# A change to a kernel

A Trainium2 kernel in raw Bass. Each change is traced through the code before it is run; then its result is given, and at the end why.

## The inputs

From the reference program:

~~~python
D_MODEL = 1024
BATCH = 1
SEQ = 128
DEPTH = 2
DEC_BATCH = 1
DEC_SEQ = 256
PAST_LEN = 128
GRID_W = 64
N_HEAD_A = 4
HD_A = 64
DV_A = 2 * HD_A
WIDTH_A = N_HEAD_A * DV_A
N_HEAD_B = 4
DK_B = 128
DV_B = 128
WIDTH_B = N_HEAD_B * DV_B
N_HEAD_C = 8
N_KV_C = 2
HD_C = 64
WIDTH_C = N_HEAD_C * HD_C
N_BRANCH = 3
D_FF = 2816
CHUNK = 64
Q_BLOCK = 128
ROPE_THETA = 10000.0
EPS = 1e-6
COL_SIZES = (
    N_HEAD_A * 2 * HD_A, N_HEAD_A * 2 * HD_A, WIDTH_A,
    N_HEAD_B * DK_B, WIDTH_B, N_HEAD_B * DK_B, N_HEAD_B * DK_B, WIDTH_B,
    WIDTH_C, N_KV_C * HD_C, N_KV_C * HD_C,
    N_BRANCH * D_MODEL,
)
COL_SPLITS = tuple(int(s) for s in np.cumsum(COL_SIZES)[:-1])
D_IN = int(sum(COL_SIZES))
kernel_name = 'hybrid_diffusion_prefix_trunk_step'
_drawn_inputs = setup_inputs
def setup_inputs(seed: int = 0) -> dict:
    key = jax.random.key(seed)
    ks = jax.random.split(key, 32)
    nrm = jax.random.normal
    f32 = jnp.float32
    d = D_MODEL
    return {
        'x_prompt': nrm(ks[0], (BATCH, SEQ, d), f32),
        'x_sample': nrm(ks[1], (DEC_BATCH, DEC_SEQ, d), f32),
        'c': nrm(ks[2], (DEC_BATCH, d), f32),
        'cache_a_k': nrm(ks[3], (DEC_BATCH, DEPTH, PAST_LEN, N_HEAD_A, 2 * HD_A), f32),
        'cache_a_v': nrm(ks[4], (DEC_BATCH, DEPTH, PAST_LEN, N_HEAD_A, DV_A), f32),
        'state_hgrn': nrm(ks[5], (DEC_BATCH, DEPTH, 2, N_HEAD_B, DK_B, DV_B), f32),
        'cache_c_k': nrm(ks[6], (DEC_BATCH, DEPTH, PAST_LEN, N_KV_C, HD_C), f32),
        'cache_c_v': nrm(ks[7], (DEC_BATCH, DEPTH, PAST_LEN, N_KV_C, HD_C), f32),
        'c_ctx': nrm(ks[8], (d,), f32),
        'ada_w': nrm(ks[9], (DEPTH, d, 9 * d), f32) * d ** -0.5,
        'ada_b': 0.02 * nrm(ks[10], (DEPTH, 9 * d), f32),
        'norm_pre': 1.0 + 0.05 * nrm(ks[11], (DEPTH, 3, d), f32),
        'norm_post': 1.0 + 0.05 * nrm(ks[12], (DEPTH, 3, d), f32),
        'ffn_gate': nrm(ks[13], (DEPTH, 2, d, D_FF), f32) * d ** -0.5,
        'ffn_up': nrm(ks[14], (DEPTH, 2, d, D_FF), f32) * d ** -0.5,
        'ffn_down': nrm(ks[15], (DEPTH, 2, D_FF, d), f32) * D_FF ** -0.5,
        'w_in': nrm(ks[16], (DEPTH, d, D_IN), f32) * d ** -0.5,
        'diff_lambda': 0.1 * nrm(ks[17], (DEPTH, 4, HD_A), f32),
        'diff_subln': 1.0 + 0.05 * nrm(ks[18], (DEPTH, DV_A), f32),
        'hgrn_lb': 0.5 * nrm(ks[19], (2, DEPTH, N_HEAD_B * DK_B), f32),
        'hgrn_gnorm': 1.0 + 0.05 * nrm(ks[20], (DEPTH, DV_B), f32),
        'gqa_qnorm': 1.0 + 0.05 * nrm(ks[21], (DEPTH, HD_C), f32),
        'gqa_knorm': 1.0 + 0.05 * nrm(ks[22], (DEPTH, HD_C), f32),
        'w_branch_a': nrm(ks[23], (DEPTH, WIDTH_A, d), f32) * WIDTH_A ** -0.5,
        'w_branch_b': nrm(ks[24], (DEPTH, WIDTH_B, d), f32) * WIDTH_B ** -0.5,
        'w_branch_c': nrm(ks[25], (DEPTH, WIDTH_C, d), f32) * WIDTH_C ** -0.5,
        'w_out': nrm(ks[26], (DEPTH, d, d), f32) * d ** -0.5,
    }
def setup_inputs(seed=0):
    import zlib
    import numpy as np
    out = dict(_drawn_inputs(seed))
    spreads = {}
    factors = {'state_hgrn': 8.0, 'gqa_qnorm': 8.0}
    for name, (base, spread) in spreads.items():
        noise = np.random.default_rng([zlib.crc32(name.encode()), seed]).standard_normal(out[name].shape)
        drawn = base * np.exp(spread * noise) if base else spread * noise
        out[name] = __import__('jax').numpy.asarray(drawn.astype(out[name].dtype))
    for name, factor in factors.items():
        out[name] = (out[name] * factor).astype(out[name].dtype)
    return out
~~~

## The kernel

This version passes the check below. Parts that the changes do not touch are left out, as marked.

~~~python
from collections import namedtuple
from contextlib import ExitStack
import math
import numpy as np
import concourse.bass as bass
from concourse import mybir
D, SEQ, LAT, DEPTH, PAST = 1024, 128, 256, 2, 128
T = SEQ + LAT
NB = T // 128
KT = D // 128
FF = 2816
FT = FF // 128
HA, HB, HC, KVC = 4, 4, 8, 2
# ... lines 14 to 19 left out
RAW, SPLIT, HOLD, GAP = 4, 4, 18, 22
AQ, AK, AV, BQ, BI, BFF, BFB, BG, CQ, CK, CV = 0, 4, 8, 12, 16, 20, 24, 28, 32, 36, 37
P_TILES = 38
# ... lines 23 to 26 left out
C_ID, C_ONE, C_HEAD, C_SWAP, C_LAM, C_DUP, C_COS, C_SIN, C_N = 0, 128, 256, 384, 512, 516, 772, 1028, 1284
Unit = namedtuple("Unit", "kind nk width src dest k0 first last rhs tag n raw raw_turn split split_turn")
class Seen:
# ... lines 30 to 33 left out
    def next(self, key, count=1):
        self.n[key] = self.n.get(key, 0) + count
        return self.n[key]
    def value(self, key, back=0):
        return self.n.get(key, 0) - back
def build(nc, io, out):
    f32, f32r, u8 = mybir.dt.float32, mybir.dt.float32r, mybir.dt.uint8
    ALU, ACT, AX = mybir.AluOpType, mybir.ActivationFunctionType, mybir.AxisListType
    MUL, ADD, SUB = ALU.mult, ALU.add, ALU.subtract
# ... lines 43 to 54 left out
    R = o
# ... lines 56 to 58 left out
    proj, r = at("proj", [128, P_TILES, T], f32, R)
# ... lines 60 to 85 left out
    silu, o = at("silu", [128, 2, T], f32, o)
    prod, o = at("prod", [128, 4, T], f32, o)
# ... lines 88 to 166 left out
    mG, o = at("mG", [128, KT, 2], f32, o)
# ... lines 168 to 180 left out
    ends, o = at("ends", [128, 2, HB * NB], f32, o)
# ... lines 182 to 184 left out
    y_sum, o = at("y_sum", [128, T], f32, o)
# ... lines 186 to 191 left out
    ident, ones = con[:, C_ID:C_ID + 128], con[:, C_ONE:C_ONE + 128]
    head_ones, swap = con[:, C_HEAD:C_HEAD + 128], con[:, C_SWAP:C_SWAP + 128]
    with ExitStack() as ctx:
        def pb(name, shape):
            return ctx.enter_context(nc.psum_tensor(name, shape, f32))
        X = [pb("X0", [128, 2, 512]), pb("X1", [128, 2, 512])]
        Ab = pb("Ab", [128, 512])
        S5, S6, S7 = pb("S5", [128, 512]), pb("S6", [128, 512]), pb("S7", [128, 512])
        G = [Ab, S7, S5, S6]
        MOD = [Ab, S7]
        SPREAD = (S6[:, 0:T], S5[:, 0:T])
        def sem(name):
            return ctx.enter_context(nc.semaphore(name))
        loaded = [sem(f"loaded{s}") for s in range(RAW + HOLD)]
        hi_ready = [sem(f"hi_ready{s}") for s in range(SPLIT)]
        lo_ready = [sem(f"lo_ready{s}") for s in range(SPLIT)]
        unit_done = [sem(f"unit_done{s}") for s in range(SPLIT)]
# ... lines 209 to 215 stand in the diff
                 "o_sq_ready o_sum_ready o_root_ready br_ready br_hi_ready split_ready "
                 "c_sq_ready c_sum_ready c_raw_ready c_root_ready a_ln_ready c_norm_done dup_ready dup_copied "
                 "rec_gate_ready f_ready logf_ready diag_in lev_free dec_ready exp_ready lev_ready lev_prod lev_taken "
                 "st_in st_exp q_dec_ready k_dec_ready kn_ready kn_copied st_ready st_taken o_ready o_taken bg_ready "
                 "sig_ready acc_ready mg_ready y_turned y_out_ready rows_out_ready tok_ready tok_root stored_a stored_c stored_s stored_y s_in_s ctx_c_in v_ready c_keys_ready").split()
        S = {n: sem(n) for n in names}
# ... lines 222 to 227 left out
        def weight(w, L, r0, nk, col, width, f=None):
            v = w[ds(L, 1), r0:r0 + nk * 128, ds(col, width)] if f is None else \
                w[ds(L, 1), f, r0:r0 + nk * 128, ds(col, width)]
            return v.rearrange("l (k p) c -> p (l k) c", p=128)
        def halves(L, w, col, dest, rhs, tag, tiles=KT, f=None):
            return [Unit("w", min(4, tiles - k0), 256, weight(io[w], L, k0 * 128, min(4, tiles - k0), col, 256, f), dest, k0,
                         k0 == 0, k0 + 4 >= tiles, rhs, tag, 0, 0, 0, 0, 0) for k0 in range(0, tiles, 4)]
        def ada(L, m0, m1):
            return [Unit("ada", 1, 1024, weight(io["ada_w"], L, k * 128, 1, m * 1024, 1024), 0, k, k == 0, k == KT - 1, "c", m,
                         0, 0, 0, 0, 0) for m in range(m0, m1) for k in range(KT)]
        def tile(L, col, tag):
            return Unit("w", KT, 128, weight(io["w_in"], L, 0, KT, col, 128), 0, 0, True, True, "h", tag, 0, 0, 0, 0, 0)
        def branch(L, b, i):
# ... lines 241 to 250 stand in the diff
        def up_units(L, f):
            u = []
            for i in range(11):
                u += halves(L, "ffn_gate", i * 256, 0, "h", ("gate", i), f=f) + halves(L, "ffn_up", i * 256, 1, "h", ("up", i), f=f)
            return u
        def down_units(L, f):
# ... lines 257 to 260 left out
        def proj_units(L):
            u = []
            for j in range(6):
                u += halves(L, "w_in", j * 256, j % 2, "h", ("proj", j))
            return u
# ... lines 266 to 274 left out
        def out_units(L):
            u = []
            for j in range(4):
                u += halves(L, "w_out", j * 256, j % 2, "mg", ("y", j))
            return u
        AFTER_C = 32
# ... lines 281 to 296 stand in the diff
        ALL, TILE_OF, tiles = [], {}, 0
        BANK, TURN, turns = [], [], [0] * 4
        ALL = []
        for name, units in PHASES.items():
            for j, u in enumerate(units):
                if u.kind == "w":
                    u = u._replace(n=len(W), split=len(W) % SPLIT, split_turn=len(W) // SPLIT)
                else:
                    u = u._replace(n=len(ALL) - len(W), raw=-1)
                if name[1] in ("fill", "merge"):
                    u = u._replace(dest=tiles)
                    for m in range(u.width // 128):
                        TILE_OF[name[0], u.tag[0], u.tag[1] * (u.width // 128) + m] = tiles + m
                        bank = (tiles + m) % 2 if name[1] == "fill" and j < AFTER_C else (tiles + m) % 4
                        BANK.append(bank)
# ... lines 312 to 321 left out
        for name, units in PHASES.items():
# ... lines 323 to 325 left out
            last = [u for u in PHASES[L, ("up0", "fill", "up1")[n]] if u.kind == "w"][-1]
            y_units = [u for u in PHASES[L, ("down0", "out", "down1")[n]] if u.kind == "w"]
            if n == 1:
                READERS[name] = [last] * 9 + [y_units[1]] * 9
                behind = [last.n + 4 + j for j in range(9)] + [last.n + 14 + j // 3 for j in range(9)]
            else:
                READERS[name] = [last] * 11 + [y_units[18 + i] for i in (1, 1, 1, 1, 2, 2, 3)]
                behind = [last.n + 8 + j for j in range(11)]
# ... lines 334 to 383 left out
        def _(sp):
            seen = Seen()
            def stream(n0, n1):
                for u in ALL[n0:n1]:
                    if u.raw >= RAW:
                        reader = READERS[u.raw_turn][u.raw - RAW]
                        sp.wait_ge(unit_done[reader.split], reader.split_turn + 1)
                    elif u.raw_turn:
                        before = RING[u.raw_turn * RAW + u.raw - RAW]
                        if before.kind == "w":
                            sp.wait_ge(lo_ready[before.split], before.split_turn + 1)
                        else:
                            sp.wait_ge(S["ada_used"], before.n + 1)
                    sp.dma_start(raw_of(u).rearrange("p (k c) -> p k c", c=u.width), u.src).then_inc(loaded[u.raw], 16)
# ... lines 398 to 419 left out
        def _(pool):
            seen = Seen()
            def lows(upto):
                for u in W[seen.value("low"):min(upto, len(W))]:
# ... lines 424 to 426 left out
                    for part in (slice(0, half), slice(half, 2 * half)):
                        ins = nc.gpsimd.tensor_tensor(slot(w_lo, u)[:, part], raw_of(u)[:, part], slot(w_hi, u)[:, part], SUB)
# ... lines 429 to 432 left out
            def rec_decays():
                pool.wait_ge(S["diag_in"], seen.next("diag_in"))
                for n, (l, half) in enumerate(ITEMS):
                    par, b = LEVELS[l], LEVELS[l] // 2
                    for d in range(2 if l else 0):
                        src = (b_f, b_b)[d][:, half * 768:half * 768 + 768].rearrange("p (n c) -> p n c", c=par)
                        dst = dec[d][:, :].rearrange("p (n c) -> p n c", c=par)
# ... lines 440 to 459 left out
        def _(pe):
# ... lines 461 to 475 left out
            def gemm(u):
# ... lines 477 to 484 left out
                mm.then_inc(unit_done[u.split], 1)
# ... lines 486 to 493 left out
            def ada_unit(u):
                if u.raw < 0:
                    pe.wait_ge(loaded[RAW + u.n], 16)
                else:
                    pe.wait_ge(loaded[u.raw], 16 * (u.raw_turn + 1 + (RAW <= u.raw < RAW + 16)))
                g = u.n // KT
                if u.first and g >= 2:
                    pe.wait_ge(S["ada_copied"], g - 1)
                w = raw_of(u).rearrange("p (t q c) -> p q t c", q=4, c=32)
                for q in range(4):
                    mm = nc.tensor.matmul(MOD[g % 2][32 * q:32 * q + 32, 0:256].rearrange("p (t c) -> p t c", c=32),
                                          c_col[:, u.k0, :], w[:, q, :, :], start=u.first, stop=u.last, tile_position=(0, 32 * q))
                mm.then_inc(S["ada_used"], 1)
                if u.last:
                    seen.next("group")
            def stream(units, moving=None):
                units = list(units)
                if callable(moving):
                    head = [u for u in units if u.kind == "w"][:4]
                    moving(head)
                    units = [u for u in units if u not in head]
                    moving = None
                n = 0
                for u in units:
                    if u.kind == "ada":
                        ada_unit(u)
                        continue
                    if moving and n < len(moving) - 1:
                        pe.wait_ge(S[moving[0]], moving[1 + n])
                    n += 1
                    pe.wait_ge(lo_ready[u.split], u.split_turn + 1)
                    if u.first:
                        pe.wait_ge(x_free[u.dest], seen.next(("xf", u.dest)))
                    for m in range(2):
                        mm = product(X[u.dest][:, m, 0:T], u, m, u.k0, u.first, u.last)
                        if m == 0 and u.last and u.tag == ("y", 3):
                            mm.then_inc(S["half_done"], 1)
                    mm.then_inc(unit_done[u.split], 1)
            def by_tiles(head):
                def part(u, k):
                    if k % 4 == 0:
                        pe.wait_ge(lo_ready[u.split], u.split_turn + 1)
                        if u.first:
                            pe.wait_ge(x_free[u.dest], seen.next(("xf", u.dest)))
                    for m in range(2):
                        mm = product(X[u.dest][:, m, 0:T], u, m, u.k0, k == 0, k == KT - 1, (k % 4,))
                    if k % 4 == 3:
                        mm.then_inc(unit_done[u.split], 1)
                for k in range(4):
                    pe.wait_ge(S["h_ready"], seen.next("h_ready"))
                    part(head[0], k)
                    part(head[1], k)
                for k in range(4, KT):
                    pe.wait_ge(S["h_ready"], seen.next("h_ready"))
                    part(head[2], k)
                for k in range(4, KT):
                    part(head[3], k)
            def tokens(rows):
                return [rows[:, b * 128:b * 128 + 128] for b in range(NB)]
            def token_sums(dst, rows, start, stop):
                for b, r in enumerate(tokens(rows)):
                    mm = nc.tensor.matmul(dst[:, 0:NB], r, pick[:, NB - 1 - b:2 * NB - 1 - b], start=start and b == 0,
                                          stop=stop and b == NB - 1)
# ... lines 557 to 593 stand in the diff
                for k in range(KT):
                    pe.wait_ge(S["x_sq_ready"], seen.next("x_sq_ready"))
                    mm = token_sums(S5, sq[:, k, :], k == 0, k == KT - 1)
                    if k % 2 and k // 2 < len(units):
                        ada_unit(units[k // 2])
                mm.then_inc(S["sum_ready"], 1)
                pe.wait_ge(S["r_ready"], seen.next("r_ready"))
                spread(SPREAD[0], r_t)
# ... lines 602 to 745 left out
            def pairs_of_act():
                last = seen.next("act_ready", 11)
# ... lines 748 to 805 left out
            nc.tensor.transpose(S5[:, 2 * V_ROWS:2 * V_ROWS + M_ROWS], rows[0:M_ROWS, 2, :],
                                ident[0:M_ROWS, 0:M_ROWS]).then_inc(S["rows_turned"], 1)
# ... lines 808 to 836 left out
            pe.wait_ge(S["ada_copied"], seen.value("group"))
            pe.wait_ge(S["root_ready"], 6 * DEPTH)
            spread(SPREAD[0], r_q)
            banks = [(X[0][:, 0, :], X[0][:, 1, :]), (X[1][:, 0, :], X[1][:, 1, :]), (Ab[:, :], S7[:, :])]
            for c in range(4):
                pe.wait_ge(S["x_ready"], KT + 2 * c + 2)
                for b in range(NB):
                    for k in (2 * c, 2 * c + 1):
                        mm = nc.tensor.transpose(banks[b][k // 4][:, k % 4 * 128:k % 4 * 128 + 128],
                                                 x[:, k, b * 128:b * 128 + 128], ident)
# ... lines 847 to 849 left out
        def _(act):
            seen = Seen()
            A = nc.scalar.activation
            def highs(upto):
                for u in W[seen.value("high"):min(upto, len(W))]:
                    seen.next("high")
                    act.wait_ge(loaded[u.raw], 16 * (u.raw_turn + 1))
# ... lines 857 to 869 stand in the diff
                        gate_out(u)
                    if u.tag == ("yc", 3):
                        act.wait_ge(unit_done[u.split], u.split_turn + 1)
                        for d in range(2):
                            act.dma_start(s_in[:, d, :, :], io["state_hgrn"][ds(L, 1), d].rearrange("l h k v -> k (l h) v")) \
                                .then_inc(S["s_in_s"], 16)
                    highs(u.n + SPLIT + 1)
            def gate_out(u):
                (kind, m), g = u.tag, u.dest
                act.wait_ge(unit_done[u.split], u.split_turn + 1)
# ... lines 880 to 886 left out
                dst, m4 = (gate_b, m) if kind == "gb" else (gates, m % 4)
                A(dst[:, m4, :], G[BANK[g]][:, 0:T], ACT.Copy).then_inc(g_free[BANK[g]], 1)
# ... lines 889 to 895 left out
            def inverse_root(parts, scale, dst, src):
                for out_, sums in parts:
                    ins = A(out_, sums, ACT.Ln, bias=eps[:, 0:1], scale=scale)
                ins.then_inc(S["act_step"], 1)
                act.wait_ge(S["act_step"], seen.next("act_step"))
                return A(dst, src, ACT.Exp, scale=-0.5)
            def root_of_sums(sums):
                A(r_q[:, :], sums, ACT.Sqrt, bias=eps[:, 0:1], scale=1.0 / D).then_inc(S["root_ready"], 1)
            def gap(units, upto):
                highs(upto)
                act.wait_ge(S["x_sum_made"], seen.next("x_sum_made"))
                root_of_sums(x_sum[:, :])
                act.wait_ge(S["ada_used"], units[:9][-1].n + 1)
# ... lines 909 to 913 left out
            def x_squares(k0, k1):
                for k in range(k0, k1):
                    act.wait_ge(S["x_ready"], seen.next("x_ready"))
                    A(sq[:, k, :], x[:, k, :], ACT.Square).then_inc(S["x_sq_ready"], 1)
            def h_highs(k0, k1):
                for k in range(k0, k1):
                    act.wait_ge(S["norm_ready"], seen.next("norm_ready"))
                    for g, (t0, t1) in enumerate(((0, SEQ), (SEQ, T))):
                        ins = A(h_hi[:, k, t0:t1], sq[:, k, t0:t1], ACT.Identity, bias=mB[:, k, g:g + 1])
                    ins.then_inc(S["hh_ready"], 1)
            def gate_silu(u):
                act.wait_ge(unit_done[u.split], u.split_turn + 1)
                act.wait_ge(S["act_ready"], seen.next("act_ready"))
                A(silu[:, :, :], X[0][:, :, 0:T], ACT.Silu).then_inc(x_free[0], 1)
            def y_squares(halves_done, cross):
                def squared(u, k):
# ... lines 930 to 959 stand in the diff
                             o_rt[:, :, :], o_rt[:, :, :]).then_inc(S["o_root_ready"], 1)
            def norm_of_c(n):
                if n == 2:
                    act.wait_ge(S["nat_copied"], seen.value("nat_copied"))
                    act.dma_start(ctx_ck[:, :], io["cache_c_k"][ds(L, 1)].rearrange("l t c -> t (l c)")) \
                        .then_inc(S["ctx_c_in"], 16)
                    act.dma_start(ctx_cv[:, :], io["cache_c_v"][ds(L, 1)].rearrange("l t c -> t (l c)")) \
                        .then_inc(S["ctx_c_in"], 16)
                if n == 3:
                    evicted("p", CK)
                    A(c_sq[:, :, :], proj[:, CQ:CQ + 5, :], ACT.Square).then_inc(S["c_sq_ready"], 1)
# ... lines 971 to 974 left out
            def gates_of_b(n):
                if n in (0, 3):
# ... lines 977 to 980 left out
                    A(zz, zz, ACT.Sigmoid, scale=-1.0).then_inc(S["rec_gate_ready"], 1)
# ... lines 982 to 985 left out
                if n == 8:
                    evicted("p", BG + 3)
                    A(proj[:, BQ:BQ + 4, :], proj[:, BQ:BQ + 4, :], ACT.Silu)
                    A(proj[:, BG:BG + 4, :], proj[:, BG:BG + 4, :], ACT.Silu).then_inc(S["bg_ready"], 1)
# ... lines 990 to 1019 left out
            def mixer(L):
# ... lines 1021 to 1027 left out
                A(a_sq[:, :, :], proj[:, AQ:AQ + 4, :], ACT.Square).then_inc(S["o_sq_ready"], 1)
# ... lines 1029 to 1031 left out
                A(a_rt[:, 1, :], S6[:, 0:T], ACT.Ln, bias=eps[:, 0:1], scale=1.0 / 128).then_inc(S["a_ln_ready"], 1)
# ... lines 1033 to 1035 left out
                A(a_rt[:, 3, :], S6[:, 0:T], ACT.Ln, bias=eps[:, 0:1], scale=1.0 / 128).then_inc(S["a_ln_ready"], 1)
                act.wait_ge(S["a_ln_ready"], 2 * L + 2)
                A(a_rt[:, :, :], a_rt[:, :, :], ACT.Exp, scale=-0.5).then_inc(S["o_root_ready"], 1)
# ... lines 1039 to 1053 left out
                A(br[2][0][:, :, :], proj[:, CQ:CQ + 4, :], ACT.Copy).then_inc(S["br_hi_ready"], 1)
                fill(PRELUDE)
                def decays(n):
                    if n == 0:
                        act.wait_ge(S["diag_in"], seen.next("diag_in"))
                    for d in range(2):
                        if n == 1:
                            act.wait_ge(S["lev_ready"], 28 * L + 1 + d)
                        if n < 2:
                            for j in range(6):
                                t0 = (6 * n + j) * 128
                                src, to = (b_f, b_b)[d][:, t0:t0 + 128], dec[d][:, j * 128:j * 128 + 128]
                                A(to[:, 0:64], src[:, 0:64], ACT.Exp, bias=(b_f, b_b)[d][:, t0 + 63 + d:t0 + 64 + d], scale=-1.0)
                                ins = A(to[:, 64:], src[:, 64:], ACT.Exp, bias=neg_mid[:, d, 6 * n + j:6 * n + j + 1])
                            ins.then_inc(S["exp_ready"], 1)
# ... lines 1069 to 1101 left out
                A(o_sq[:, :, :], proj[:, BQ:BQ + 4, :], ACT.Square).then_inc(S["o_sq_ready"], 1)
# ... lines 1103 to 1106 left out
                A(br[1][0][:, :, :], proj[:, BQ:BQ + 4, :], ACT.Copy).then_inc(S["br_hi_ready"], 1)
                fill(3)
                for u in PHASES[L, "merge"]:
# ... lines 1110 to 1112 left out
                    highs(u.n + SPLIT + 1)
# ... lines 1114 to 1118 left out
            A(omlb[:, 1, :, :], lb_d[:, :, :], ACT.Sigmoid, scale=-1.0)
            root_table()
            x_squares(0, KT)
            act.wait_ge(S["sum_ready"], seen.next("sum_ready"))
            root_of_sums(S5[:, 0:NB])
            highs(2)
            h_highs(0, 2)
            highs(SPLIT)
# ... lines 1127 to 1149 stand in the diff
            for n in (0, 1, 2, 4):
                b, a = n % NB, n // NB
                act.wait_ge(S["y_turned"], n + 1)
                act.wait_ge(S["tok_root"], 1)
                A(x_out[:, b, a * 512:a * 512 + 512], ((X[0], X[1])[b][:, a, :] if b < 2 else (Ab, S7)[a][:, :]), ACT.Identity,
                  scale=r_tok[:, b:b + 1]) \
                    .then_inc(S["y_out_ready"], 1)
# ... lines 1157 to 1161 left out
        def _(dve):
# ... lines 1163 to 1167 left out
            def step(ins):
                ins.then_inc(S["dve_step"], 1)
                dve.wait_ge(S["dve_step"], seen.next("dve_step"))
# ... lines 1171 to 1180 left out
            def stream(units, outputs, early=None, behind=3):
                for u in units:
                    if u.kind == "ada":
                        if u.last:
                            ada_take(u)
                        continue
                    if u.last and u.tag[0] in outputs:
                        if u.tag == ("y", 3):
                            dve.wait_ge(S["half_done"], seen.next("half_done"))
                        else:
                            dve.wait_ge(unit_done[u.split], u.split_turn + 1)
                        outputs[u.tag[0]](u, u.tag[1])
                    if early and u.first and u.tag == ("y", behind):
                        early()
            def tile_wait(u, m):
                if m == 0 and u.width == 256:
                    dve.wait_ge(S["half_done"], seen.next("half_done"))
                else:
                    dve.wait_ge(unit_done[u.split], u.split_turn + 1)
            def fill(count):
                for u in PHASES[L, "fill"][seen.next("fill", count) - count - 58 * L:][:count]:
                    kind, i = u.tag
                    if kind == "p":
                        tile_wait(u, 0)
                        V.tensor_scalar(proj[:, i, :], G[BANK[u.dest]][:, 0:T], 1.0, None, MUL).then_inc(g_free[BANK[u.dest]], 1)
                    if kind in ("ya", "yc"):
                        if i % 2 == 0:
                            dve.wait_ge(S["gate_ready"], 6 * L + i // 2 + 1 + 2 * (kind == "yc"))
                        for m in range(2):
# ... lines 1210 to 1214 left out
                            else:
# ... lines 1216 to 1218 left out
                                V.tensor_tensor(acc(t), acc(t), gates[:, t % 4, :], ADD).then_inc(S["gate_free"], 1)
            def merge():
# ... lines 1221 to 1225 left out
                for u in PHASES[L, "merge"]:
                    for m in range(2):
# ... lines 1228 to 1232 left out
                        V.tensor_tensor(gate_b[:, t, :], gate_b[:, t, :], acc(t), ADD).then_inc(S["sum_made"], 1)
# ... lines 1234 to 1236 left out
            def low_rows(b, t0):
                dve.wait_ge(S["br_hi_ready"], seen.next("br_hi_ready"))
                V.tensor_tensor(br[b][1][:, :, :], proj[:, t0:t0 + 4, :], br[b][0][:, :, :], SUB).then_inc(S["split_ready"], 1)
# ... lines 1240 to 1251 left out
            def marked(ins):
                ins.then_inc(S["dve_step"], 1)
                return seen.next("dve_step")
            GROUPS = list(enumerate(((0, SEQ), (SEQ, T))))
            def inverse_root():
                dve.wait_ge(S["root_ready"], seen.next("root_ready"))
                V.reciprocal(r_t[:, :], r_q[:, :]).then_inc(S["r_ready"], 1)
                dve.wait_ge(S["r_ready"], seen.next("r_ready"))
            def first_pre():
                inverse_root()
                V.tensor_copy(x_sum[:, :], S5[:, 0:NB])
                first = [u for u in PHASES["first"] if u.last]
                ada_take(first[0])
                scales(0, 0)
                dve.wait_ge(S["spread_ready"], seen.next("spread_ready"))
                for k in range(KT):
                    for g, (t0, t1) in GROUPS:
                        ins = V.scalar_tensor_tensor(sq[:, k, t0:t1], x[:, k, t0:t1], mA[:, k, g:g + 1], SPREAD[0][:, t0:t1], MUL, MUL)
# ... lines 1270 to 1273 left out
                dve.sem_inc(S["norm_ready"], KT)
                dve.wait_ge(S["norm_ready"], seen.next("my_norm", KT))
                for k in range(KT):
                    low(k)
            def low(k):
                dve.wait_ge(S["hh_ready"], seen.next("hh_ready"))
                for g, (t0, t1) in GROUPS:
                    ins = V.scalar_tensor_tensor(h_lo[:, k, t0:t1], sq[:, k, t0:t1], mB[:, k, g:g + 1],
                                                 h_hi[:, k, t0:t1], ADD, SUB)
                ins.then_inc(S["h_ready"], 1)
            def post_factors(L, n):
                dve.wait_ge(S["mod_taken"], MOD_READY[L, 3 * n + 2])
                m0 = (3 * n + 2) * KT
                step(V.tensor_tensor(mG[:, :, :], mod[:, m0:m0 + KT, :], layer_vec(L, m0), ADD))
# ... lines 1288 to 1293 stand in the diff
                    step(V.tensor_tensor(x[:, k, :], x[:, k, :], y[:, k, :], ADD))
                inverse_root()
                dve.wait_ge(S["spread_ready"], seen.next("spread_ready"))
                add_to_x(0)
                dve.wait_ge(S["cross_ready"], seen.next("cross_ready"))
                step(V.tensor_tensor(grown[:, :], X[0][:, 1, 0:NB], r_t[:, :], MUL))
                step(V.scalar_tensor_tensor(grown[:, :], X[0][:, 0, 0:NB], 2.0, grown[:, :], MUL, ADD))
# ... lines 1301 to 1308 stand in the diff
                for k in range(KT):
# ... lines 1310 to 1316 stand in the diff
                    if k + 3 < KT:
                        add_to_x(k + 3)
                    dve.wait_ge(S["norm_ready"], seen.next("my_norm"))
                low(KT - 1)
            def last_post():
                dve.wait_ge(S["root_ready"], seen.next("root_ready"))
                step(V.reciprocal(r_tok[:, :], r_q[:, :]))
                dve.sem_inc(S["tok_root"], 1)
                dve.wait_ge(S["spread_ready"], seen.next("spread_ready"))
                for c in range(4):
                    t = slice(2 * c, 2 * c + 2)
                    step(V.tensor_tensor(x[:, t, :], x[:, t, :], wide(SPREAD[0], 2), MUL))
                    if c < 3:
                        V.tensor_tensor(x[:, t, :], x[:, t, :], y[:, t, :], ADD).then_inc(S["x_ready"], 2)
                    else:
                        for k in (2 * c, 2 * c + 1):
                            V.tensor_tensor(x[:, k, :], x[:, k, :], y[:, k, :], ADD).then_inc(S["x_ready"], 1)
            def up_out(u, i):
                dve.wait_ge(x_free[0], seen.next(("mine", 0)))
                V.tensor_tensor(prod[:, 0:2, :], X[1][:, :, 0:T], silu[:, :, :], MUL).then_inc(x_free[1], 1)
                dve.wait_ge(x_free[1], seen.next(("mine", 1)))
                step(V.tensor_scalar(act_hi[:, ds(i * 2, 2), :], prod[:, 0:2, :], 1.0, None, MUL))
# ... lines 1339 to 1354 stand in the diff
                        step(V.tensor_tensor(part[:, :], x[:, k, :], y[:, k, :], MUL))
                        step(V.tensor_tensor(y_sum[:, :], y_sum[:, :], part[:, :], ADD))
                    else:
                        V.tensor_tensor(part[:, :], x[:, k, :], y[:, k, :], MUL).then_inc(S["parts_ready"], 1)
                def added(k):
                    dve.wait_ge(S["c_made" if cross else "y_sq_ready"], KT * seen.value("y_phases") + k + 1)
# ... lines 1361 to 1389 stand in the diff
                return go
            def proj_out():
                def go(u, i):
                    V.tensor_scalar(proj[:, ds(i * 2, 2), :], X[u.dest][:, :, 0:T], 64 ** -0.5 if 2 * i < AK else 1.0, None, MUL) \
                        .then_inc(x_free[u.dest], 1)
                    dve.wait_ge(x_free[u.dest], seen.next(("mine", u.dest)))
                    dve.sem_inc(S["proj_ready"], 1)
                return go
            def rope(tile0, tiles, xb):
# ... lines 1399 to 1407 left out
                V.tensor_tensor(v, tt, uu, ADD).then_inc(S["rope_done"], 1)
                dve.wait_ge(S["rope_done"], seen.next("my_rope"))
            def attention(kind):
# ... lines 1411 to 1429 left out
                def take(n):
# ... lines 1431 to 1433 left out
                    if kind == "a":
                        V.tensor_copy(proj[:, AQ + h, t], S5[:, 0:128]).then_inc(S["out_taken"], 1)
                    else:
                        V.tensor_copy(proj[0:64, CQ + h, t], S5[0:64, 0:128])
                        V.tensor_copy(proj[64:128, CQ + h, t], S6[64:128, 0:128]).then_inc(S["out_taken"], 1)
# ... lines 1439 to 1474 left out
            def gates_of_b(n):
                if n in (1, 2, 4, 5):
# ... lines 1477 to 1480 left out
                    for h in (0, 1) if n in (1, 4) else (2, 3):
                        V.tensor_scalar(bd[:, h * T:h * T + T], bd[:, h * T:h * T + T], lbl[:, 1, d, h:h + 1],
                                        lbl[:, 0, d, h:h + 1], MUL, ADD)
                        ins = V.tensor_scalar(proj[:, z + h, :], proj[:, z + h, :], lbl[:, 1, d, h:h + 1], None, MUL)
# ... lines 1485 to 1487 left out
                if n in (6, 7, 8, 9):
                    src, dst = ((b_f, b_f), (b_b, scan_b))[n // 8]
                    if n in (6, 8):
                        dve.wait_ge(S["logf_ready"], seen.next("logf_ready"))
                    for h in (0, 1) if n in (6, 8) else (2, 3):
                        ins = V.tensor_tensor_scan(dst[:, h * T:h * T + T], reset[:, :], src[:, h * T:h * T + T], 0.0, MUL, ADD)
# ... lines 1494 to 1500 left out
            def recurrence():
# ... lines 1502 to 1554 left out
                for h in range(HB):
                    ins = V.tensor_tensor(ks4[:, h], e4[:, 0, h, 0:2].unsqueeze(2).broadcast_to([128, 2, 128]), bf4[:, h, 0:2, :], SUB)
                ins.then_inc(S["st_exp"], 1)
                for h in range(HB):
                    ins = V.tensor_tensor(qs4[:, h], e4[:, 1, h, 1:3].unsqueeze(2).broadcast_to([128, 2, 128]), bb4[:, h, 1:3, :], SUB)
# ... lines 1560 to 1564 left out
                for d in range(2):
# ... lines 1566 to 1568 left out
                    if d == 0:
                        dve.wait_ge(S["exp_ready"], seen.next("exp_ready", 2))
                        pb4 = proj[:, BFB:BFB + 4, :].rearrange("p h (b t) -> p h b t", b=NB)
                        for h in range(HB):
                            ins = V.tensor_tensor(ks4[:, h], ks4[:, h], pb4[:, h, 0:3:2, :], MUL)
# ... lines 1574 to 1598 left out
            def mixer(L):
# ... lines 1600 to 1622 left out
                for g in range(KVC):
# ... lines 1624 to 1628 left out
                    ins = V.tensor_copy(c_vd[:, g, 3, :, :], wide(ctx_cv[:, g * 64:g * 64 + 64], 2))
# ... lines 1630 to 1769 left out
~~~

## The check

Each version is built for the chip and then run in the instruction-level simulator with its race detector on. The run must end, and the outputs must be finite and agree with the reference within bounds. A version can fail by a data race, a semaphore race, a deadlock, NaN or inf, wrong values, a read of memory that it has not written, or a refusal by the build. The simulator fills memory that was never written with NaN and refuses most reads of bytes that still belong to an earlier tile.

## Change 1, to the kernel above

~~~diff
--- before.py
+++ after.py
@@ -209,7 +209,7 @@
         x_free = [sem("x0_free"), sem("x1_free")]
         g_free = [sem(f"g{b}_free") for b in range(4)]
         names = ("const_in table_in mask_in rows_in lam_in_s lam_ready x_in xs_in rows_turned vec_ready c_ready c_zero x_turned x_copied x_ready "
-                 "x_sq_ready y_sq_ready g_made c_made y_added parts_ready x_sum_made cross_ready spread_ready r_ready sum_ready root_ready norm_ready hh_ready h_ready silu_ready act_ready "
+                 "x_sq_ready y_sq_ready g_made c_made y_added parts_ready x_sum_made cross_ready mg_factor_made spread_ready r_ready sum_ready root_ready norm_ready hh_ready h_ready silu_ready act_ready "
                  "dve_step act_step half_done gate_ready gate_free sum_made mg_hi_ready ada_used ada_copied mod_taken "
                  "proj_ready ctx_in nat_ready nat_copied nat_out swap_ready rope_done scores_ready max_ready "
                  "probs_ready comb_ready turned_ready turned_copied out_ready out_taken "
@@ -241,10 +241,17 @@
             return Unit("w", 4, 256, weight(io[f"w_branch_{'abc'[b]}"], L, 0, 4, i * 256, 256), 0, 0, True, True, ("br", b),
                         (f"y{'abc'[b]}", i), 0, 0, 0, 0, 0)
         def between(units, riders, first=0, rest=0):
-            out_, n, r = units[:first], len(units) - first - rest, len(riders)
+            out_, n, r = units[:first], len(units) - first - rest, len(riders) // 2
             for j, u in enumerate(units[first:]):
                 out_.append(u)
-                out_ += riders[j * r // n:(j + 1) * r // n]
+                out_ += riders[j * r // n * 2:(j + 1) * r // n * 2]
+            return out_ + riders[r * 2:]
+        def beside(units, riders, first=0, rest=0):
+            out_, n = units[:first], len(units) - first - rest
+            for j, u in enumerate(units[first:]):
+                out_.append(u)
+                if j + 1 == n // 2:
+                    out_ += riders
             return out_
         def paired(units):
             return [units[0], units[2], units[1], units[3], *units[4:]]
@@ -281,16 +288,16 @@
         PHASES, W = {"first": ada(0, 1, 2) + ada(0, 0, 1)}, []
         for L in range(DEPTH):
             riders = ada(L, 2, 5) if L == 0 else ada(L, 2, 5)[GAP:]
-            PHASES[L, "up0"] = between(paired(up_units(L, 0)), riders[:16], SPLIT)
+            PHASES[L, "up0"] = (between if L == 0 else beside)(paired(up_units(L, 0)), riders[:16], SPLIT)
             PHASES[L, "down0"] = between(down_units(L, 0), riders[16:], 0, 6)
             PHASES[L, "gap0"] = ada(L, 5, 8)[:GAP]
-            PHASES[L, "proj"] = between(paired(proj_units(L)), ada(L, 5, 8)[GAP:], SPLIT, 2)
+            PHASES[L, "proj"] = beside(paired(proj_units(L)), ada(L, 5, 8)[GAP:], SPLIT, 2)
             PHASES[L, "fill"] = fill_units(L)
             PHASES[L, "merge"] = merge_units(L)
             PHASES[L, "out"] = out_units(L)
             riders = ada(L, 8, 9) + (ada(L + 1, 0, 2) if L + 1 < DEPTH else [])
             PHASES[L, "gap1"] = riders[:GAP]
-            PHASES[L, "up1"] = between(paired(up_units(L, 1)), riders[GAP:], SPLIT)
+            PHASES[L, "up1"] = beside(paired(up_units(L, 1)), riders[GAP:], SPLIT)
             PHASES[L, "down1"] = down_units(L, 1)
             if L + 1 < DEPTH:
                 PHASES[L, "gap2"] = ada(L + 1, 2, 5)[:GAP]
@@ -557,37 +564,31 @@
                 return mm
             def spread(dst, col):
                 for b in range(NB):
-                    mm = nc.tensor.matmul(dst[:, b * 128:b * 128 + 128], col[:, b:b + 1].broadcast_to([128, 128]), ident,
-                                          start=True, stop=True)
+                    mm = nc.tensor.transpose(dst[:, b * 128:b * 128 + 128], col[:, b:b + 1].broadcast_to([128, 128]), ident)
                 mm.then_inc(S["spread_ready"], 1)
             def y_sums():
+                pe.wait_ge(S["y_sq_ready"], seen.next("y_sq_ready", KT))
+                token_sums(S5, prod[:, 2, :], True, False)
                 pe.wait_ge(S["parts_ready"], seen.next("parts_ready"))
-                token_sums(S5, silu[:, 0, :], True, False)
-                pe.wait_ge(S["y_sq_ready"], seen.next("y_sq_ready", KT) - 1)
-                token_sums(S5, prod[:, 0, :], False, False)
-                pe.wait_ge(S["y_sq_ready"], seen.value("y_sq_ready"))
-                token_sums(S5, prod[:, 2, :], False, True).then_inc(S["sum_ready"], 1)
+                token_sums(S5, silu[:, 0, :], False, True).then_inc(S["sum_ready"], 1)
             def gap(units):
+                ada_unit(units[0])
                 y_sums()
-                for u in units[:2]:
-                    ada_unit(u)
+                pe.wait_ge(x_free[0], seen.value(("xf", 0)) + 1)
+                token_sums(X[0][:, 0, 0:NB], y_sum, True, False)
+                ada_unit(units[1])
                 pe.wait_ge(S["r_ready"], seen.next("r_ready"))
                 spread(SPREAD[0], r_t)
-                pe.wait_ge(x_free[0], seen.value(("xf", 0)) + 1)
-                pe.wait_ge(S["parts_ready"], seen.next("parts_ready"))
-                token_sums(X[0][:, 0, 0:NB], y_sum, True, False)
-                pe.wait_ge(S["c_made"], seen.next("c_made", KT) - 1)
                 token_sums(X[0][:, 1, 0:NB], silu[:, 1, :], True, False)
-                token_sums(X[0][:, 1, 0:NB], prod[:, 1, :], False, False)
                 pe.wait_ge(S["parts_ready"], seen.next("parts_ready"))
                 token_sums(X[0][:, 0, 0:NB], part, False, True)
-                pe.wait_ge(S["c_made"], seen.value("c_made"))
+                pe.wait_ge(S["c_made"], seen.next("c_made", KT))
                 token_sums(X[0][:, 1, 0:NB], prod[:, 3, :], False, True).then_inc(S["cross_ready"], 1)
-                for u in units[2:5]:
+                for u in units[2:6]:
                     ada_unit(u)
                 pe.wait_ge(S["r_ready"], seen.next("r_ready"))
                 spread(SPREAD[1], r_t)
-                for u in units[5:]:
+                for u in units[6:]:
                     ada_unit(u)
                 return by_tiles
             def x_sums(units):
@@ -857,13 +858,16 @@
                     if u.split_turn:
                         act.wait_ge(unit_done[u.split], u.split_turn)
                     A(slot(w_hi, u), raw_of(u), ACT.Copy).then_inc(hi_ready[u.split], 1)
-            def stream(units, outputs):
+            def stream(units, output, behind=None):
                 for u in units:
                     if u.kind == "w":
-                        if u.last and u.tag[0] in outputs:
-                            outputs[u.tag[0]](u)
+                        ends = output and u.last and u.tag[0] in ("gate", "y")
+                        if ends:
+                            output(u)
                         if u.tag != ("y", 3) or not u.last:
                             highs(u.n + SPLIT + 1)
+                        if ends and behind:
+                            behind(u)
             def fill(count):
                 for u in PHASES[L, "fill"][seen.next("fill", count) - count - 58 * L:][:count]:
                     if u.tag[0][0] == "g":
@@ -930,30 +934,41 @@
                     if k >= 3:
                         act.wait_ge(S["y_added"], seen.next("y_added"))
                     A(prod[:, k % 2 * 2, :] if k else silu[:, 0, :], X[u.dest][:, k % 2, 0:T], ACT.Square).then_inc(S["y_sq_ready"], 1)
+                def gated(u, k):
+                    for g, (t0, t1) in enumerate(((0, SEQ), (SEQ, T))):
+                        ins = A(y[:, k, t0:t1], X[u.dest][:, k % 2, t0:t1], ACT.Identity, scale=mG[:, k, g:g + 1])
+                    ins.then_inc(S["g_made"], 1)
+                    seen.next("g_made")
                 def gated_squared(k):
-                    act.wait_ge(S["g_made"], seen.next("g_made"))
-                    A(prod[:, k % 2 * 2 + 1, :] if k else silu[:, 1, :], y[:, k, :], ACT.Square).then_inc(S["c_made"], 1)
+                    if cross:
+                        act.wait_ge(S["g_made"], KT * seen.value("y_phases") + k + 1)
+                        A(prod[:, k % 2 * 2 + 1, :] if k else silu[:, 1, :], y[:, k, :], ACT.Square).then_inc(S["c_made"], 1)
                 def go(u):
                     i = u.tag[1]
                     if i < 3:
                         act.wait_ge(unit_done[u.split], u.split_turn + 1)
+                        if i == 0:
+                            act.wait_ge(S["mg_factor_made"], seen.next("mg_factor_made"))
                         for k in (2 * i, 2 * i + 1):
                             squared(u, k)
-                        for k in (2 * i, 2 * i + 1):
-                            if cross:
-                                gated_squared(k)
+                            gated(u, k)
                         return
                     act.wait_ge(S["half_done"], halves_done)
                     squared(u, 6)
-                    if cross:
-                        gated_squared(6)
+                    gated(u, 6)
+                    gated_squared(6)
                     act.wait_ge(unit_done[u.split], u.split_turn + 1)
                     squared(u, 7)
+                    gated(u, 7)
                     act.wait_ge(S["sum_ready"], seen.next("sum_ready"))
                     root_of_sums(S5[:, 0:NB])
-                    if cross:
-                        gated_squared(7)
-                return go
+                    gated_squared(7)
+                    seen.next("y_phases")
+                def behind(u):
+                    if u.tag[1] < 3:
+                        for k in (2 * u.tag[1], 2 * u.tag[1] + 1):
+                            gated_squared(k)
+                return go, behind
             def head_roots():
                 act.wait_ge(S["o_sum_ready"], seen.next("o_sum_ready"))
                 inverse_root([(o_rt[:, 0:2, :], X[0][:, :, 0:T]), (o_rt[:, 2:4, :], X[1][:, :, 0:T])], 1.0 / 128,
@@ -1127,23 +1142,23 @@
             h_highs(2, KT)
             silu_table()
             for L in range(DEPTH):
-                stream(PHASES[L, "up0"], {"gate": gate_silu})
+                stream(PHASES[L, "up0"], gate_silu)
                 if L == 0:
                     act.wait_ge(S["lam_ready"], 1)
                     A(lam_s[:, :, :], lam_s[:, :, :], ACT.Exp).then_inc(S["c_ready"], 1)
                 root_table()
-                stream(PHASES[L, "down0"], {"y": y_squares(15 * L + 1, True)})
+                stream(PHASES[L, "down0"], *y_squares(15 * L + 1, True))
                 gap(PHASES[L, "gap0"], END[L, "down0"] + SPLIT)
                 mixer_loads(L)
-                stream(PHASES[L, "proj"], {})
+                stream(PHASES[L, "proj"], None)
                 mixer(L)
                 root_table()
-                stream(PHASES[L, "out"], {"y": y_squares(15 * L + 14, True)})
+                stream(PHASES[L, "out"], *y_squares(15 * L + 14, True))
                 gap(PHASES[L, "gap1"], END[L, "out"] + SPLIT)
                 silu_table()
-                stream(PHASES[L, "up1"], {"gate": gate_silu})
+                stream(PHASES[L, "up1"], gate_silu)
                 root_table()
-                stream(PHASES[L, "down1"], {"y": y_squares(15 * L + 15, L + 1 < DEPTH)})
+                stream(PHASES[L, "down1"], *y_squares(15 * L + 15, L + 1 < DEPTH))
                 if L + 1 < DEPTH:
                     gap(PHASES[L, "gap2"], END[L, "down1"] + SPLIT)
                     silu_table()
@@ -1288,6 +1303,7 @@
                 step(V.tensor_tensor(mG[:, :, :], mG[:, :, :], layer_vec(L, V_POST + n * KT), MUL))
                 if n != 1:
                     step(V.tensor_scalar(mG[:, :, :], mG[:, :, :], 0.5, None, MUL))
+                dve.sem_inc(S["mg_factor_made"], 1)
             def joint(units):
                 def add_to_x(k):
                     step(V.tensor_tensor(y[:, k, :], y[:, k, :], SPREAD[0], MUL))
@@ -1301,8 +1317,9 @@
                 step(V.tensor_tensor(grown[:, :], grown[:, :], r_t[:, :], MUL))
                 step(V.scalar_tensor_tensor(grown[:, :], x_sum[:, :], -1.0, grown[:, :], MUL, ALU.max))
                 V.tensor_tensor(x_sum[:, :], x_sum[:, :], grown[:, :], ADD).then_inc(S["x_sum_made"], 1)
-                add_to_x(1)
+                step(V.tensor_tensor(y[:, 1, :], y[:, 1, :], SPREAD[0], MUL))
                 inverse_root()
+                step(V.tensor_tensor(x[:, 1, :], x[:, 1, :], y[:, 1, :], ADD))
                 add_to_x(2)
                 dve.wait_ge(S["spread_ready"], seen.next("spread_ready"))
                 dve.wait_ge(S["ada_used"], units[2].n + 1)
@@ -1310,7 +1327,7 @@
                     for g, (t0, t1) in GROUPS:
                         ins = V.scalar_tensor_tensor(sq[:, k, t0:t1], x[:, k, t0:t1], mA[:, k, g:g + 1], SPREAD[1][:, t0:t1], MUL, MUL)
                     ins.then_inc(S["norm_ready"], 1)
-                    if k == 3:
+                    if k == 1:
                         ada_take(units[7])
                     if k:
                         low(k - 1)
@@ -1339,16 +1356,10 @@
                 V.tensor_tensor(act_lo[:, ds(i * 2, 2), :], prod[:, 0:2, :], act_hi[:, ds(i * 2, 2), :], SUB) \
                     .then_inc(S["act_ready"], 1)
             def y_out(cross):
-                def gated(u, k):
-                    dve.wait_ge(S["y_sq_ready"], KT * seen.value("y_phases") + k + 1)
-                    for g, (t0, t1) in GROUPS:
-                        ins = V.tensor_scalar(y[:, k, t0:t1], X[u.dest][:, k % 2, t0:t1], mG[:, k, g:g + 1], None, MUL)
-                    ins.then_inc(S["g_made"], 1)
-                    seen.next("g_made")
                 def with_x(k):
+                    dve.wait_ge(S["g_made"], KT * seen.value("y_phases") + k + 1)
                     if not cross:
                         return
-                    dve.wait_ge(S["g_made"], KT * seen.value("y_phases") + k + 1)
                     if k == 0:
                         V.tensor_tensor(y_sum[:, :], x[:, k, :], y[:, k, :], MUL)
                     elif k < KT - 1:
@@ -1361,29 +1372,21 @@
                     if k:
                         n, at_ = 2 if cross else 1, k % 2 * 2
                         step(V.tensor_tensor(silu[:, 0:n, :], silu[:, 0:n, :], prod[:, at_:at_ + n, :], ADD))
-                        dve.sem_inc(S["y_added"], 1)
+                        dve.sem_inc(S["parts_ready" if k == 6 else "y_added"], 1)
                 def freed(u):
-                    dve.wait_ge(S["g_made"], seen.value("g_made"))
+                    dve.wait_ge(S["g_made"], KT * seen.value("y_phases") + 2 * u.tag[1] + 2)
                     dve.sem_inc(x_free[u.dest], 1)
                     seen.next(("mine", u.dest))
                 def go(u, i):
                     if i < 3:
-                        for k in (2 * i, 2 * i + 1):
-                            gated(u, k)
                         freed(u)
                         for k in (2 * i, 2 * i + 1):
                             with_x(k)
                         for k in (2 * i, 2 * i + 1):
                             added(k)
-                        if i == 2:
-                            dve.sem_inc(S["parts_ready"], 1)
                         return
-                    gated(u, 6)
                     with_x(6)
-                    if cross:
-                        dve.sem_inc(S["parts_ready"], 1)
-                    dve.wait_ge(unit_done[u.split], u.split_turn + 1)
-                    gated(u, 7)
+                    added(6)
                     with_x(7)
                     freed(u)
                     seen.next("y_phases")
~~~

### Trace

**Step 1. The hunks.**
- Names: `mg_factor_made` is added.
- `between` places riders in pairs; new `beside` puts all riders after one unit.
- PHASES: up0 of L=1, proj and up1 use `beside`.
- PE: `spread` uses transposes (S6, S5). `y_sums` reads `prod[:, 2]`, then `silu[:, 0]`. `gap` reorders ada units and the X[0] sums.
- ACT `stream` takes one output and a `behind` callback.
- ACT `y_squares` gains `gated`, which writes `y` from X with `mG`.
- ACT calls are adapted.
- DVE: `post_factors` increments `mg_factor_made`; `joint` splits `add_to_x(1)` and moves `ada_take(units[7])` from k 3 to k 1.
- DVE `y_out` loses `gated`, gains `added(6)`; `parts_ready`, `freed` and their waits change.

**Step 2. Rider placement.** Is any rider lost or doubled? up0 at L=0: 44 units, first 4, n=40, 16 riders, r=8. At j=0 the slice is [0:0]; at j=4, [0:2]; at j=39, [14:16]; the tail `riders[16:]` is empty. down0 at L=0: 24 units, n=18, 8 riders, r=4. j=17 gives [6:8]; j=22 gives [8:10], which is empty. With no riders r=0 and all slices are empty. `beside` always has 2 riders or none: proj has n=12-4-2=6, so they follow j=2; up has n=40, so they follow j=19. Each list is emitted once and group order stays as it was.

**Step 3. Ring and ada waits.** Can the pairs lock the raw ring? A load waits for the occupant four ring places earlier, through `lo_ready` or `ada_used`. ACT's `highs(u.n + SPLIT + 1)` reaches weight n+4. If two ada units stand between weights n+1 and n+2, that load needs at most the last ada used, which PE runs after weight n+1, already split. Weight n+1, if first, needs the other X bank, whose consumer came earlier in ACT and DVE order. No cycle. In an ada group's first unit `ada_copied >= g - 1` asks only for group g-2, taken earlier in DVE's list. The ring construction is partly left out, but it is built from `PHASES`.

**Step 4. `spread`.** `transpose(dst, col.broadcast, ident)` gives in.T @ identity: dst[i, j] = col[j], as the matmul did. Everything is f32, so the output dtype equals the input's, and the Trainium skill's page on PSUM lets a transpose write its input dtype uncast. It also says `first_mm` clears bits, not data, over the bank. The three blocks use disjoint columns and none accumulates, so earlier blocks survive. Zero-step stationary data was the operand of the old matmul too. Legal and equal.

**Step 5. `mG` across engines.** ACT reads `scale=mG[:, k, g:g + 1]`, a per-partition pointer in SBUF, legal on ScalarE. Who orders the write? Every write of `mG` goes through `step`, which waits for completion, and `dve.sem_inc(S["mg_factor_made"], 1)` follows. ACT waits `seen.next("mg_factor_made")` at i=0. The call sites are left out, but the old DVE `gated(u, 0)` read `mG` in `go`, so the call precedes that in DVE order. Overwriting by the next phase: `with_x(7)` waits `g_made` at KT*phases+8 before DVE goes on, the cross-free phase included, since the wait now stands above `if not cross`. One increment, one wait per phase.

**Step 6. ACT and DVE through one cross phase (phase 0).** Is there a cycle between `y_added` and `c_made`?
- i=0: ACT squares and gates k=0,1 (`g_made` 2), runs `highs`, then `behind` gives `c_made` 2. DVE `freed` waits `g_made` 2, then `added(0)`, `added(1)` wait `c_made` 1, 2; `y_added` becomes 1.
- i=1: `squared(3)` waits `y_added` 1, met. `behind` gives `c_made` 4; DVE brings `y_added` to 3.
- i=2: k=4 waits 2, k=5 waits 3. `c_made` 6, `y_added` 5.
- i=3: `squared(6)` waits 4, `gated(6)`, `gated_squared(6)` gives `c_made` 7. `squared(7)` waits 5. DVE does `with_x(6)` on `g_made` 7 and `added(6)` on `c_made` 7, incrementing `parts_ready`.

`highs` between `go` and `behind` waits only on loads, and on `unit_done` of units up to u itself. Five `y_added` increments meet five waits (k=3..7). No cycle.

**Step 7. Buffer reuse in `prod`.** k=3 writes `prod[:, 2]` after `added(1)` read slots 2 and 3; k=6 writes slots 0 and 1 after `added(4)`; k=7 writes 2 and 3 after `added(5)`. `gated_squared` follows `squared` of the same k on ACT, so it inherits the wait. ACT reading its own `y` waits on `g_made`, as a same-engine dependency wants. ACT advances `y_phases` after `gated_squared(7)`, and `behind` does nothing for tag 3, so no target is off by KT.

**Step 8. X banks.** ACT alone now reads X in y phases. For k=6, ACT reads X[1] half 0 after `half_done` while PE writes half 1, a different bank. k=7 comes after `unit_done`. `freed` waits `KT * phases + 2 * 3 + 2` = 8 at the end, so PE gets each bank only after the gating. DVE's dropped `unit_done` wait guarded only the removed X read.

**Step 9. PE sums.** `y_sums` waits eight `y_sq_ready`; `prod[:, 2]` is then square 7. `parts_ready` from `added(6)` covers `silu[:, 0]` with squares 0 to 6: all eight counted once. That increment also follows the stepped `y_sum` update of `with_x(6)`, so reading `y_sum` and `silu[:, 1]` afterwards is ordered. The second `parts_ready` comes from `part` in `with_x(7)`. Two increments, two waits; in the last phase one and one, since `part` is skipped there and only `y_sums` remains. `prod[:, 3]` waits eight `c_made`. S5 finishes before `root_of_sums`; the X[0] groups lie in separate banks.

Could ACT's `sum_ready` wait block `added(6)`? `gated_squared(6)` stands before it, and `gated_squared(7)` is needed only for `cross_ready`. Closed.

**Step 10. `gap` and `joint`.** `ada_unit(units[0])` before `y_sums` writes Ab or S7, not S5 or X; in gap1 those banks served the merge, whose results the out matmuls already consumed. `units[6:]` follows the second spread. `ada_take(units[7])` at k=1 waits for PE's unit 7, which needs nothing later from DVE. units[16], first of its group, waits for that take, which now comes earlier. With 8 units (L=1, gap1) the slices still hold. In `joint`, x[:, 1] is added before its `sq` use; `inverse_root` rewrites `r_t` after `spread_ready` showed PE had read it.

**Step 11. `y` on ACT.** Earlier readers of `y` in `joint` precede the `h` that feeds the next phase's matmuls, so `unit_done` orders ACT behind them. Any address overlay of `y` is in lines left out.

**Step 12. Weighing.** Counts, buffer turns and bank accesses all close. The riskiest new access is ACT's read of `mG`, closed by `act.wait_ge(S["mg_factor_made"], ...)` after the stepped writes, and by the `g_made` wait in `with_x` against overwriting. The remaining doubt lies in unprinted call sites and overlays. The forecast is a pass.

Verdict before the run: it passes the check (chance of passing: 83 in 100).

### Result

The version passed the check. It also gave the right result on a Trainium2 chip.

## Why change 1 passed

A near version failed with a data race:

~~~text
RaceCondition: Single-core race (core 0)
READ(mG_172) without proper synchronization with prior op WRITE(mG_172) which is DVE instruction #102, but this READ is only synchronized with DVE instructions through #97.
Prior Instruction I-19133 : DVE TensorScalarPtr wait:S[dve_step]>=21 out=[dt.float32@mG_172_set:[[16, 128], [1, 16]]] in=[dt.float32@mG_172_set:[[16, 128], [1, 16]], 0.5] op0=AluOpType.mult reverse0=False op1=AluOpType.bypass reverse1=False apply_transpose=False is_tensor_scalar_addr=False is_scalar_tensor_tensor=False is_tensor_tensor_scan=False negate_second_output=False  update:S[dve_step]++1
[cut]
~~~

From that version to this one:

~~~diff
--- before.py
+++ after.py
@@ -210,5 +210,5 @@
         g_free = [sem(f"g{b}_free") for b in range(4)]
         names = ("const_in table_in mask_in rows_in lam_in_s lam_ready x_in xs_in rows_turned vec_ready c_ready c_zero x_turned x_copied x_ready "
-                 "x_sq_ready y_sq_ready g_made c_made y_added parts_ready x_sum_made cross_ready spread_ready r_ready sum_ready root_ready norm_ready hh_ready h_ready silu_ready act_ready "
+                 "x_sq_ready y_sq_ready g_made c_made y_added parts_ready x_sum_made cross_ready mg_factor_made spread_ready r_ready sum_ready root_ready norm_ready hh_ready h_ready silu_ready act_ready "
                  "dve_step act_step half_done gate_ready gate_free sum_made mg_hi_ready ada_used ada_copied mod_taken "
                  "proj_ready ctx_in nat_ready nat_copied nat_out swap_ready rope_done scores_ready max_ready "
@@ -948,4 +948,6 @@
                     if i < 3:
                         act.wait_ge(unit_done[u.split], u.split_turn + 1)
+                        if i == 0:
+                            act.wait_ge(S["mg_factor_made"], seen.next("mg_factor_made"))
                         for k in (2 * i, 2 * i + 1):
                             squared(u, k)
@@ -1302,4 +1304,5 @@
                 if n != 1:
                     step(V.tensor_scalar(mG[:, :, :], mG[:, :, :], 0.5, None, MUL))
+                dve.sem_inc(S["mg_factor_made"], 1)
             def joint(units):
                 def add_to_x(k):
~~~

The change moves the gating of `y` from DVE to ACT, so `mG` is now written on one engine and read on another. DVE program order together with `step` used to cover the read; neither orders ACT.

The line that keeps it right is `dve.sem_inc(S["mg_factor_made"], 1)` at the end of `post_factors`. There every write of `mG` has passed through `step`, which waits for `dve_step`. ACT meets it with `act.wait_ge(S["mg_factor_made"], seen.next("mg_factor_made"))` at i = 0, before `scale=mG[:, k, g:g + 1]`.

The near version lacks only these two lines, the `if i == 0:` above the wait, and the name. Its message names the DVE write `TensorScalarPtr` times 0.5 on `mG_172`, DVE instruction #102. It says the read is synchronized only through #97. The write is the last `step` in `post_factors`. The reading instruction is cut from the message; it is likely ACT's first `gated`, since `gated` is the only printed read of `mG` outside DVE. ACT's other waits there, `unit_done` and none on `y_added` before k = 3, say nothing of that write.

The rule comes from a skill page (engines run in parallel and synchronize only through semaphores) and from the message. The reverse hazard, the next phase overwriting `mG`, is closed by the wait on `g_made` in `with_x`, placed above `if not cross`.

The trace in hindsight. The forecast was right. Step 5 decided it: it followed the `mG` writes through `step`, the increment and ACT's wait, which are the lines the near version lacks.

Recounted: five `y_added` increments (k = 1 to 5) meet five waits (k = 3 to 7); `g_made` and `c_made` reach 8 per cross phase; two `parts_ready` increments meet two waits, or one and one without `cross`.

Steps 3, 5, 8, 10 and 11 leaned on left-out lines: ring construction, the `post_factors` call sites, the banks of `down_units`, the merge's use of Ab and S7, and overlays of `y`. The pass shows that none of these broke the simulator run; the separate chip result was also right.

To carry over. When a computation moves to another engine, check each small operand it reads, such as a per-partition scale, for a semaphore from the last write and one back before the next overwrite.
